# A change to a kernel

A Trainium2 kernel in Tile. Each change is traced through the code before it is run; then its result is given, and at the end why.

## The inputs

From the reference program:

~~~python
D_MODEL = 1024
BATCH = 1
SEQ = 256
DEPTH = 2
GRID_W = 64
CTX_LEN = 256
N_SUB = 3
N_MOD = 3 * N_SUB
D_FF = 2816
FFN_RES = 0.5
NORM_EPS = 1e-6
CHUNK = 128
D_A = 768
A_GROUPS = 6
A_GROUP_DIM = D_A // A_GROUPS
D_B = D_MODEL - D_A
S5_GROUP = 16
S5_GROUPS = D_B // S5_GROUP
S5_STATE = 64
N_DIR = 2
N_HEADS = 8
N_KV_HEADS = 2
HEAD_DIM = D_MODEL // N_HEADS
Q_PER_KV = N_HEADS // N_KV_HEADS
Q_DIM = N_HEADS * HEAD_DIM
KV_DIM = N_KV_HEADS * HEAD_DIM
ROPE_AXIS_DIM = HEAD_DIM // 2
ROPE_HALF = ROPE_AXIS_DIM // 2
ROPE_THETA = 10000.0
Q_BLOCK = 128
N_EVEN = (DEPTH + 1) // 2
N_ODD = DEPTH // 2
kernel_name = "hybrid_sgu_s5_gqa_prefix_dit_block"
~~~

The reference program's inputs, by name, type and shape:

~~~text
x: float32 [1, 256, 1024]
c: float32 [1, 1024]
ctx: float32 [1, 256, 1024]
c_ctx: float32 [1024]
w_mod: float32 [2, 1024, 9216]
b_mod: float32 [2, 9216]
norm_pre: float32 [2, 3, 1024]
norm_post: float32 [2, 3, 1024]
ffn_w_in: float32 [2, 2, 1024, 5632]
ffn_w_out: float32 [2, 2, 2816, 1024]
ab_w_in: float32 [1, 1024, 1792]
ab_w_out: float32 [1, 1024, 1024]
sgu_norm_g: float32 [1, 768]
sgu_w: float32 [1, 6, 128, 128]
sgu_b: float32 [1, 6, 128]
s5_lam_re: float32 [1, 2, 16, 64]
s5_lam_im: float32 [1, 2, 16, 64]
s5_log_step: float32 [1, 2, 16]
s5_b_re: float32 [1, 2, 16, 64, 16]
s5_b_im: float32 [1, 2, 16, 64, 16]
s5_c_re: float32 [1, 2, 16, 16, 64]
s5_c_im: float32 [1, 2, 16, 16, 64]
s5_d: float32 [1, 256]
s5_glu_w: float32 [1, 256, 256]
s5_glu_b: float32 [1, 256]
attn_w_qkv: float32 [1, 1024, 1536]
attn_w_out: float32 [1, 1024, 1024]
attn_q_norm: float32 [1, 128]
attn_k_norm: float32 [1, 128]
~~~

## The kernel

This version passes the check below. Parts that the changes do not touch are left out, as marked.

~~~python
import math
from contextlib import ExitStack
import numpy as np
import concourse.bacc as bacc
import concourse.bass as bass
import concourse.tile as tile
from concourse import mybir
from concourse.bass_utils import run_bass_kernel_spmd
F32 = mybir.dt.float32
F32R = mybir.dt.float32r
I32 = mybir.dt.int32
BF = mybir.dt.bfloat16
# ... lines 13 to 23 left out
def rev(t):
    st = t.ap[-1][0]
    return bass.AP(tensor=t.tensor, offset=t.offset + 63 * st,
                   ap=[list(x) for x in t.ap[:-1]] + [[64 * st, 2], [-st, 64]])
def two(t):
    return t.rearrange("p (a b) -> p a b", a=2)
class S5Prep:
    def __init__(self, K, pool, dram, small, d_bc):
        self.K, self.pool, self.sm = K, pool, small
        nc = K.nc
        self.dE = dram.tile([8, 128, 512], F32, name="dE")
        self.dP = dram.tile([8, 128, 1280], F32, name="dP")
        self.bc = pool.tile([128, 8, 2, 4, 16], F32, name="s5bc")
        self.d_bc = d_bc
# ... lines 38 to 44 left out
    def exp(self, dst, x):
        nc = self.K.nc
        V = self.K.nc.vector
# ... lines 48 to 50 left out
        V.tensor_scalar(n, xc, LOG2E, MAGIC, op0=ALU.mult, op1=ALU.add)
        V.tensor_scalar(n, n, MAGIC, None, op0=ALU.subtract)
        V.scalar_tensor_tensor(r, n, -LN2_HI, xc, op0=ALU.mult, op1=ALU.add)
        V.scalar_tensor_tensor(r, n, -LN2_LO, r, op0=ALU.mult, op1=ALU.add)
        V.tensor_scalar(self.n2, n, 127.0, None, op0=ALU.add)
        V.tensor_scalar(self.n2, self.n2, 23, None, op0=ALU.logical_shift_left)
        V.tensor_scalar(q, r, 1.0 / math.factorial(8), None, op0=ALU.mult)
        for i in range(7, 0, -1):
            V.scalar_tensor_tensor(q, q, 1.0 / math.factorial(i), r, op0=ALU.add, op1=ALU.mult)
        V.scalar_tensor_tensor(q, q, 1.0, self.n2.bitcast(F32), op0=ALU.add, op1=ALU.mult)
        V.scalar_tensor_tensor(dst, x, -87.0, q, op0=ALU.is_gt, op1=ALU.mult)
        self.nw = m
    def sincos(self, s, c, a):
        V = self.K.nc.vector
        m = self.nw
        n, r, h2, q, p = (self.new() for _ in range(5))
        V.tensor_scalar(n, a, 1.0 / TWO_PI, MAGIC, op0=ALU.mult, op1=ALU.add)
        V.tensor_scalar(n, n, MAGIC, None, op0=ALU.subtract)
        V.scalar_tensor_tensor(r, n, -C1, a, op0=ALU.mult, op1=ALU.add)
        V.scalar_tensor_tensor(r, n, -C2, r, op0=ALU.mult, op1=ALU.add)
        V.scalar_tensor_tensor(r, n, -C3, r, op0=ALU.mult, op1=ALU.add)
        V.tensor_scalar(r, r, 0.5, None, op0=ALU.mult)
        V.tensor_tensor(h2, r, r, op=ALU.mult)
        V.tensor_scalar(q, h2, 1.0 / math.factorial(13), None, op0=ALU.mult)
        V.tensor_scalar(p, h2, -1.0 / math.factorial(14), None, op0=ALU.mult)
        for i in range(12, 1, -2):
            sg = 1.0 if i % 4 == 0 else -1.0
            if i > 2:
                V.scalar_tensor_tensor(q, q, -sg / math.factorial(i - 1), h2, op0=ALU.add, op1=ALU.mult)
            V.scalar_tensor_tensor(p, p, sg / math.factorial(i), h2, op0=ALU.add, op1=ALU.mult)
        V.scalar_tensor_tensor(q, q, 1.0, r, op0=ALU.add, op1=ALU.mult)
        V.tensor_scalar(p, p, 1.0, None, op0=ALU.add)
        V.scalar_tensor_tensor(s, q, 2.0, p, op0=ALU.mult, op1=ALU.mult)
        V.scalar_tensor_tensor(c, q, -2.0, q, op0=ALU.mult, op1=ALU.mult)
        V.tensor_scalar(c, c, 1.0, None, op0=ALU.add)
        self.nw = m
    def cmul(self, ore, oim, are, aim, bre, bim):
        V = self.K.nc.vector
        m = self.nw
        t, u = self.new(), self.new()
        V.tensor_tensor(t, are, bre, op=ALU.mult)
        V.tensor_tensor(u, aim, bim, op=ALU.mult)
        V.tensor_tensor(t, t, u, op=ALU.subtract)
        V.tensor_tensor(u, are, bim, op=ALU.mult)
        V.tensor_tensor(oim, aim, bre, op=ALU.mult)
        V.tensor_tensor(oim, oim, u, op=ALU.add)
        V.tensor_copy(ore, t)
        self.nw = m
    def unit(self, re, im):
        V = self.K.nc.vector
        m = self.nw
        t, u = self.new(), self.new()
        V.tensor_tensor(t, re, re, op=ALU.mult)
        V.tensor_tensor(u, im, im, op=ALU.mult)
        V.tensor_tensor(t, t, u, op=ALU.add)
        V.tensor_scalar(t, t, -0.5, 1.5, op0=ALU.mult, op1=ALU.add)
        V.tensor_tensor(re, re, t, op=ALU.mult)
        V.tensor_tensor(im, im, t, op=ALU.mult)
        self.nw = m
    def small(self, r4):
        V = self.K.nc.vector
        pool = self.pool
        lre, lim, ls = self.sm[:, 0:16], self.sm[:, 16:32], self.sm[:, 32:48]
        dt, er, a, s, c = (self.new() for _ in range(5))
        self.exp(dt, ls)
        V.tensor_tensor(a, lre, dt, op=ALU.mult)
        self.exp(er, a)
        V.tensor_tensor(a, lim, dt, op=ALU.mult)
        self.sincos(s, c, a)
        V.tensor_tensor(r4, er, er, op=ALU.mult)
        V.tensor_tensor(r4, r4, r4, op=ALU.mult)
        LP = pool.tile([128, 2, 8, 2, 5], F32, name="s5lp")
        P = [(self.new(), self.new()) for _ in range(5)]
        V.memset(P[0][0], 1.0)
        V.memset(P[0][1], 0.0)
        V.tensor_tensor(P[1][0], er, c, op=ALU.mult)
        V.tensor_tensor(P[1][1], er, s, op=ALU.mult)
        for m in range(2, 5):
            self.cmul(*P[m], *P[m - 1], *P[1])
        def put(dst, src, i):
            for d in range(2):
                V.tensor_copy(dst[:, :, d, i[d]], src[:, d * 8:d * 8 + 8])
# ... lines 133 to 135 left out
        nre, den, wre, wim, t = (self.new() for _ in range(5))
        V.tensor_scalar(nre, P[1][0], -1.0, None, op0=ALU.add)
        V.tensor_tensor(den, lre, lre, op=ALU.mult)
        V.tensor_tensor(t, lim, lim, op=ALU.mult)
        V.tensor_tensor(den, den, t, op=ALU.add)
        V.reciprocal(den, den)
        V.tensor_tensor(wre, nre, lre, op=ALU.mult)
        V.tensor_tensor(t, P[1][1], lim, op=ALU.mult)
        V.tensor_tensor(wre, wre, t, op=ALU.add)
        V.tensor_tensor(wre, wre, den, op=ALU.mult)
        V.tensor_tensor(wim, P[1][1], lre, op=ALU.mult)
        V.tensor_tensor(t, nre, lim, op=ALU.mult)
        V.tensor_tensor(wim, wim, t, op=ALU.subtract)
        V.tensor_tensor(wim, wim, den, op=ALU.mult)
# ... lines 150 to 159 left out
        for _ in range(2):
            self.cmul(*self.ph, *self.ph, *self.ph)
            self.unit(*self.ph)
    def phasors(self):
        self.steps = [self.ph]
        for k in range(1, 7):
# ... lines 166 to 168 left out
            self.steps.append((br, bi))
    def table(self, d, q0, pool):
        G = self.K.nc.gpsimd
        E = self.E = pool.tile([128, 4, 2, 128], F32, name="s5E", tag="s5big", bufs=1)
        G.memset(E[:, :, 0, 0:1], 1.0)
        G.memset(E[:, :, 1, 0:1], 0.0)
        tmp = pool.tile([128, 2, 4, 64], F32, name="s5Et", tag="s5mid", bufs=1)
        for k in range(7):
            n = 1 << k
            i0 = d * 8 + q0
            b_r, b_i = (z[:, i0:i0 + 4].unsqueeze(2).to_broadcast([128, 4, n]) for z in self.steps[k])
            er, ei = E[:, :, 0, 0:n], E[:, :, 1, 0:n]
            t, u = tmp[:, 0, :, :n], tmp[:, 1, :, :n]
            G.tensor_tensor(t, er, b_r, op=ALU.mult)
            G.tensor_tensor(u, ei, b_i, op=ALU.mult)
            G.tensor_tensor(E[:, :, 0, n:2 * n], t, u, op=ALU.subtract)
            G.tensor_tensor(t, er, b_i, op=ALU.mult)
            G.tensor_tensor(u, ei, b_r, op=ALU.mult)
            G.tensor_tensor(E[:, :, 1, n:2 * n], t, u, op=ALU.add)
# ... lines 188 to 195 stand in the diff
        self.K.nc.gpsimd.memset(self.cz.rearrange("p a b -> p (a b)"), 0.0)
    def pair(self, q, pool):
        K = self.K
        nc = K.nc
        V = nc.vector
        bd, cz = self.bd, self.cz
        B = [self.bc[:, q, :, k, :] for k in range(4)]
        tb = pool.tile([128, 4, 2, 4, 16], F32, name="s5tb")
        tc_ = pool.tile([128, 4, 2, 5, 16], F32, name="s5tc")
        def prod(out, coef, mat, n):
            V.tensor_tensor(out, coef.unsqueeze(3).to_broadcast([128, 2, n, 16]),
                            mat.unsqueeze(2).to_broadcast([128, 2, n, 16]), op=ALU.mult)
# ... lines 208 to 218 left out
        for g in range(2):
            h = slice(64 * g, 64 * g + 64)
            for d in range(2):
                V.tensor_tensor(bd[h, 0, d, :, g, :], tb[h, 0, d], tb[h, 1, d], op=ALU.subtract)
                V.tensor_tensor(bd[h, 1, d, :, g, :], tb[h, 2, d], tb[h, 3, d], op=ALU.add)
                V.tensor_tensor(cd[h, 0, d, :, g, :], tc_[h, 0, d], tc_[h, 1, d], op=ALU.subtract)
                V.scalar_tensor_tensor(cd[h, 1, d, :, g, :], tc_[h, 2, d], -1.0, tc_[h, 3, d],
                                       op0=ALU.mult, op1=ALU.subtract)
    def pair_pe(self, q, pool):
        K = self.K
        nc = K.nc
        V = nc.vector
        bd, cz = self.bd, self.cz
        st = pool.tile([128, 640], F32, name="s5st")
        ps = K.ps("wbt")
        for d in range(2):
            for ri in range(2):
                nc.tensor.transpose(ps[:, (d * 2 + ri) * 128:(d * 2 + ri + 1) * 128],
                                    bd[:, ri, d].rearrange("p a b c -> p (a b c)"), K.ident)
        nc.scalar.activation(st[:, 0:512], ps, AF.Copy)
        pk = K.ps("kall")
# ... lines 240 to 250 left out
        V.scalar_tensor_tensor(T, K.ident, self.sm[:, 48 + q:49 + q], T, op0=ALU.mult, op1=ALU.add)
    def pair_out(self, q):
        nc = self.K.nc
        nc.sync.dma_start(self.dP[q, :, 0:640], self.st)
        nc.sync.dma_start(self.dP[q, :, 640:1280].rearrange("p (r x) -> p r x", r=2), self.cz[:, :, 96:416])
class S5Main:
    def __init__(self, K, pool, dE, dP, r4):
        self.K, self.pool, self.dE, self.dP, self.r4 = K, pool, dE, dP, r4
        nc = K.nc
# ... lines 260 to 262 left out
        for i in range(2):
            h = pool.tile([128, 2, 2, 128], F32, name=f"s5H{i}")
            nc.gpsimd.memset(h[:, :, :, 0:1], 0.0)
            self.H.append(h)
        self.par = {}
    def load(self, q):
        nc = self.K.nc
        w = self.pool.tile([128, 512], F32, name="s5w", bufs=2)
        e = self.pool.tile([128, 2, 2, 128], F32, name="s5e", bufs=2)
        p = self.pool.tile([128, 768], F32, name="s5p", bufs=3)
        nc.sync.dma_start(w, self.dP[q, :, 0:512])
        nc.sync.dma_start(e.rearrange("p a b c -> p (a b c)"), self.dE[q])
        nc.sync.dma_start(p, self.dP[q, :, 512:1280])
        self.par[q] = (w, e, p)
    def fill(self, mt, ps, s=None):
        nc = self.K.nc
        c0, nch = (0, 128) if s is None else (64 * s, 64)
        for qq in range(4):
            for j in range(4):
                src = ps[32 * qq:32 * qq + 32].rearrange("p (c j) -> p j c", j=4)[:, j]
                dst = self.u4[32 * j:32 * j + 32, 4 * mt + qq, c0:c0 + nch]
                nc.scalar.activation(dst, src, AF.Copy)
    def states(self, q):
        K = self.K
        nc = K.nc
        V, G = nc.vector, nc.gpsimd
        w, E, _ = self.par[q]
        u = self.u4[:, q]
        ps = K.ps("s5x")
# ... lines 292 to 302 left out
        for d in range(2):
            P = self.pool.tile([128, 2, 2, 128], F32, name="s5P", bufs=1)
            for k in range(2):
                V.tensor_tensor(P[:, k], X[:, d], E[:, d, k].unsqueeze(1).to_broadcast([128, 2, 128]),
                                op=ALU.mult)
            V.tensor_tensor(Xr[:, d, 0], P[:, 0, 0], P[:, 1, 1], op=ALU.subtract)
            V.tensor_tensor(Xr[:, d, 1], P[:, 0, 1], P[:, 1, 0], op=ALU.add)
            r = self.r4[:, d * 8 + q:d * 8 + q + 1].to_broadcast([128, 128])
            for ri in range(2):
                V.tensor_tensor_scan(Gs[:, d, ri], r, Xr[:, d, ri], 0.0, op0=ALU.mult, op1=ALU.add)
            Q = self.pool.tile([128, 2, 2, 128], F32, name="s5Q", bufs=1)
            for k in range(2):
                G.tensor_tensor(Q[:, k, :, 0:127], Gs[:, d, :, 0:127],
                                E[:, d, k, 0:127].unsqueeze(1).to_broadcast([128, 2, 127]), op=ALU.mult)
            G.tensor_tensor(H[:, d, 0, 1:128], Q[:, 0, 0, 0:127], Q[:, 1, 1, 0:127], op=ALU.add)
            G.tensor_tensor(H[:, d, 1, 1:128], Q[:, 0, 1, 0:127], Q[:, 1, 0, 0:127], op=ALU.subtract)
    def read_out(self, q):
        K = self.K
        nc = K.nc
        p = self.par.pop(q)[2]
        u = self.u4[:, q]
        H = self.H[q % 2]
        o = K.ps("s5yp")[:, 0:128]
# ... lines 326 to 335 left out
def host_s5(inp):
# ... lines 337 to 339 left out
    for i, n in enumerate(("s5_lam_re", "s5_lam_im")):
# ... lines 341 to 344 left out
    bc = np.empty((128, 8, 2, 4, 16), np.float32)
    for i, n in enumerate(("s5_b_re", "s5_b_im")):
        bc[:, :, :, i] = g(n).reshape(2, 8, 2, 64, 16).transpose(2, 3, 1, 0, 4).reshape(128, 8, 2, 16)
    for i, n in enumerate(("s5_c_re", "s5_c_im")):
        bc[:, :, :, 2 + i] = g(n).reshape(2, 8, 2, 16, 64).transpose(2, 4, 1, 0, 3).reshape(128, 8, 2, 16)
    return small, bc.reshape(128, 1024)
D, NT, FF = 1024, 4, 2816
# ... lines 352 to 355 left out
CTX, LAT = 0, 1
# ... lines 357 to 363 left out
class Kern:
    def __init__(self, tc, stack, I, out):
        self.tc, self.nc, self.I, self.out, self.stack = tc, tc.nc, I, out, stack
        self.mod_jobs = []
        self.chunks, self.order, self.next_load = {}, [], 0
    def setup(self):
        nc, tc, es, I = self.nc, self.tc, self.stack, self.I
        enter = es.enter_context
        self.per = enter(tc.tile_pool(name="per", bufs=1))
        self.wp = enter(tc.tile_pool(name="wp", bufs=2))
        self.tmp = enter(tc.tile_pool(name="tmp", bufs=2))
        self.psum = enter(tc.tile_pool(name="psum", bufs=8, space=PSUM))
        self.dram = enter(tc.tile_pool(name="dram", bufs=1, space=bass.MemoryType.DRAM))
        per = self.per
        self.x = per.tile([128, NT, D], F32, name="x")
        self.ccol = per.tile([128, 8, 2], F32, name="ccol")
        self.hhi = per.tile([128, 8, 512], F32R, name="hhi")
        self.hlo = per.tile([128, 8, 512], F32R, name="hlo")
# ... lines 382 to 389 left out
        self.junk_a = per.tile([128, 512], BF, name="junka")
# ... lines 391 to 399 left out
    def load_upto(self, n):
        nc = self.nc
        while self.next_load < min(n, len(self.order)):
            c = self.order[self.next_load]
            raw = self.wp.tile([128, 2048], F32, name="wraw", tag="wraw", bufs=2)
            self.mark_dma = nc.sync.dma_start(raw, self.I["wts"][c]).ins
            hi = self.wp.tile([128, 2048], F32R, name="whi", tag="whi", bufs=3)
            lo = self.wp.tile([128, 2048], F32R, name="wlo", tag="wlo", bufs=3)
            nc.scalar.activation(hi, raw, AF.Copy)
            nc.vector.tensor_tensor(lo, raw, hi.bitcast(F32), op=ALU.subtract)
            self.chunks[self.next_load] = (hi, lo)
            self.next_load += 1
    def chunk(self, ahead=2):
        i = self.used
        self.used += 1
        self.load_upto(i + 1 + ahead)
        return self.chunks.pop(i)
    used = 0
    def mod_queue(self, layer, idxs, streams):
        for idx in idxs:
# ... lines 420 to 425 stand in the diff
            self.mod_due -= 1
            if not self.mod_jobs:
                return
            layer, idx, dt, streams = self.mod_jobs.pop(0)
            t = self.wp.tile([128, D], F32, name="mraw", tag="mraw", bufs=2)
            nc.sync.dma_start(t, self.I["wmod"][layer, idx * 8 + dt])
            for s in streams:
                nc.vector.scalar_tensor_tensor(self.junk_v, t, 1.0, self.cond[:, s], op0=ALU.mult, op1=ALU.mult,
                                               accum_out=self.mod[:, layer, s, idx * 8 + dt:idx * 8 + dt + 1])
                if dt == 7:
                    m = self.mod[:, layer, s, idx * 8:idx * 8 + 8]
                    nc.vector.tensor_tensor(m, m, self.bmod[:, layer, idx * 8:idx * 8 + 8], op=ALU.add)
# ... lines 438 to 444 stand in the diff
        for s in streams:
            nc.vector.scalar_tensor_tensor(self.A[:, s], self.mod[:, layer, s, (3 * j + 1) * 8:(3 * j + 2) * 8], 1.0,
                                           self.gpre[:, layer, j], op0=ALU.add, op1=ALU.mult)
    def gate_rows(self, layer, j, weight, streams):
        nc = self.nc
        self.mods_need(layer, 3 * j + 2)
        gg = {}
        for s in streams:
            col = self.tmp.tile([128, 8], F32, name="ggc")
            nc.vector.scalar_tensor_tensor(col, self.mod[:, layer, s, (3 * j + 2) * 8:(3 * j + 3) * 8], weight,
                                           self.gpost[:, layer, j], op0=ALU.mult, op1=ALU.mult)
            g = self.tmp.tile([128, D], F32, name="gg", tag="gg", bufs=2)
            for h in range(2):
                p = self.ps("ggp")
                for k in range(4):
                    nc.tensor.transpose(p[:, k * 128:(k + 1) * 128],
                                        col[:, 4 * h + k:4 * h + k + 1].to_broadcast([128, 128]), self.ident)
# ... lines 462 to 464 left out
    def rstd(self, ms, n=1):
        nc = self.nc
        nc.gpsimd.tensor_scalar(ms, ms, EPS, None, op0=ALU.add)
        nc.gpsimd.tensor_tensor(ms, ms, self.mh[:, :n], op=ALU.pow)
    def post(self, t, y, gg):
        nc = self.nc
        ss = self.tmp.tile([128, 4], F32, name="ssy", bufs=4)
        for h in range(2):
            nc.scalar.activation(self.junk_a, y[h], AF.Square, scale=1.0 / 32.0, accum_out=ss[:, h:h + 1])
            nc.vector.tensor_tensor(y[h], y[h], gg[:, h * 512:(h + 1) * 512], op=ALU.mult)
        nc.vector.tensor_tensor(ss[:, 2:3], ss[:, 0:1], ss[:, 1:2], op=ALU.add)
        self.rstd(ss[:, 2:3])
        for h in range(2):
            sl = slice(h * 512, (h + 1) * 512)
            nc.vector.scalar_tensor_tensor(self.x[:, t, sl], y[h], ss[:, 2:3], self.x[:, t, sl],
                                           op0=ALU.mult, op1=ALU.add)
    def pre(self, t):
        nc = self.nc
        ss = self.tmp.tile([128, 4], F32, name="ssx", bufs=4)
        for h in range(2):
            nc.scalar.activation(self.junk_a, self.x[:, t, h * 512:(h + 1) * 512], AF.Square, scale=1.0 / 32.0,
                                 accum_out=ss[:, h:h + 1])
        nc.vector.tensor_tensor(ss[:, 2:3], ss[:, 0:1], ss[:, 1:2], op=ALU.add)
        self.rstd(ss[:, 2:3])
        xn = self.tmp.tile([128, D], F32, name="xn", bufs=2)
        nc.vector.tensor_scalar(xn, self.x[:, t], ss[:, 2:3], None, op0=ALU.mult)
        self.xn[t] = xn
    def pre_t(self, toks, layer, j):
        nc = self.nc
        s, nt = toks[0] // 2, len(toks)
        n = 128 * nt
        xn = [self.xn.pop(t) for t in toks]
        per = 512 // n
        for k0 in range(0, 8, per):
            p = self.ps("tp")
            for a in range(per):
                for b in range(nt):
                    nc.tensor.transpose(p[:, a * n + b * 128:a * n + (b + 1) * 128],
# ... lines 503 to 514 stand in the diff
            w1, w2 = hi[:, k, col:col + 128], lo[:, k, col:col + 128]
            nc.tensor.matmul(out, w1, self.hhi[:, k, sl], start=(k == 0), stop=False)
            nc.tensor.matmul(out, w1, self.hlo[:, k, sl], start=False, stop=False)
            nc.tensor.matmul(out, w2, self.hhi[:, k, sl], start=False, stop=(k == 7))
    def mm_a_stat(self, outs, ahi, alo, whi, wlo, first, last):
        nc = self.nc
        for i, o in enumerate(outs):
            nc.tensor.matmul(o, ahi, whi[i], start=first, stop=False)
# ... lines 523 to 529 stand in the diff
            for f in range(2):
                sl = slice(t * 128 - t0 + self.a_off, t * 128 - t0 + self.a_off + 128)
# ... lines 532 to 553 stand in the diff
    def boundary(self, layer, j, weight, streams, nxt):
        gg = self.gate_rows(layer, j, weight, streams)
        if nxt:
            self.scale_cols(*nxt)
        both = len(streams) == 2
        def finish(t, y):
            s = t // 2
            self.post(t, y, gg[s])
            if nxt is None:
                self.nc.sync.dma_start(self.out[(t - 2) * 128:(t - 1) * 128], self.x[:, t])
            elif s in nxt[2]:
                self.pre(t)
                if not both:
                    self.h_wait.append(([t], *nxt[:2]))
                elif t % 2:
                    self.h_wait.append(([t - 1, t], *nxt[:2]))
        return finish
    def h_ready(self):
        if self.h_wait:
            self.pre_t(*self.h_wait.pop(0))
    def ffn(self, layer, which, order, nxt, extra=None):
# ... lines 575 to 577 left out
        c0 = 0 if both else 256 * order[0]
        ntok = 256 * len(order)
        with tc.tile_pool(name="act", bufs=1, reuse_waits="tile") as ap:
            act = ap.tile([128, NF, ntok], F32, name="act")
            def swiglu(f, g, u, sl):
                a = act[:, f, sl.start - c0:sl.stop - c0]
                nc.scalar.activation(a, g, AF.Silu)
                self.mark = nc.vector.tensor_tensor(a, u, a, op=ALU.mult).ins
            def split(f, w, sl):
                n = sl.stop - sl.start
                p = self.ps("gu")
                self.mm_w_stat(p[:, 0:n], *w, 0, sl)
                self.mm_w_stat(p[:, n:2 * n], *w, 128, sl)
                swiglu(f, p[:, 0:n], p[:, n:2 * n], sl)
            def wv(ahead=2):
                return [p.rearrange("p (k n) -> p k n", k=8) for p in self.chunk(ahead)]
            def first():
                n = 256 if both else 128
# ... lines 596 to 609 stand in the diff
                if both:
                    g, u = self.ps("g"), self.ps("u")
                    self.mm_w_stat(g, *w, 0, sl)
                    self.mm_w_stat(u, *w, 128, sl)
                    swiglu(f, g, u, sl)
# ... lines 615 to 621 stand in the diff
                    first()
# ... lines 623 to 634 stand in the diff
                finish = self.boundary(layer, j, 0.5, sorted(order), nxt)
                def parts(c):
                    hi = fb.tile([128, 2, ntok], F32R, name="ahi")
                    lo = fb.tile([128, 2, ntok], F32R, name="alo")
                    src = act[:, 2 * c:2 * c + 2]
                    nc.scalar.activation(hi, src, AF.Copy)
                    nc.vector.tensor_tensor(lo, src, hi.bitcast(F32), op=ALU.subtract)
                    return hi, lo
                self.out_proj(N_FOUT, parts, [t for s in order for t in (2 * s, 2 * s + 1)], finish)
    def s5_prep(self, pool):
        pr = self.s5 = S5Prep(self, pool, self.dram, self.s5s, self.I["s5b"])
        self.nc.sync.dma_start(self.s5s, self.I["s5s"])
        pr.small(self.r4)
        pr.phasors()
        self.start()
        jobs = {}
        def at(f, job, *a):
# ... lines 652 to 664 stand in the diff
        V = nc.vector
        with tc.tile_pool(name="m0", bufs=1, reuse_waits="tile") as mp:
            S = S5Main(self, mp, self.s5.dE, self.s5.dP, self.r4)
            uT = mp.tile([128, 6, 512], F32, name="uT")
            wsT = mp.tile([128, 6, 128], F32, name="wsT")
            bsB = mp.tile([128, 6, 128], F32, name="bsB")
            sc = mp.tile([128, 8], F32, name="sgc")
            glw = mp.tile([128, 2, 256], F32, name="glw")
            nc.sync.dma_start(wsT.rearrange("p g t -> p (g t)"), I["sguw"])
            nc.sync.dma_start(bsB.rearrange("p g t -> p (g t)"), I["sgub"].to_broadcast([128, 768]))
            nc.sync.dma_start(sc, I["sgc"])
            nc.sync.dma_start(glw.rearrange("p k n -> p (k n)"), I["gluw"])
            def wv(ahead=2):
                return [p.rearrange("p (k n) -> p k n", k=8) for p in self.chunk(ahead)]
# ... lines 679 to 685 left out
            def value(b, w, t):
                if b not in vals:
                    vals[b] = (mp.tile([128, NT, 256], F32, name="vh", bufs=2),
                               mp.tile([128, NT, 2, 2], F32, name="mv", bufs=2),
                               mp.tile([128, 8], F32, name="rsv", bufs=2))
                vh, mv, rs = vals[b]
                o = self.ps("v")[:, 0:256]
                tok = slice(t * 128, t * 128 + 128)
                for k in range(8):
                    a1, a2 = self.hhi[:, k, tok], self.hlo[:, k, tok]
                    nc.tensor.matmul(o, a1, w[0][:, k], start=(k == 0), stop=False)
                    nc.tensor.matmul(o, a1, w[1][:, k], start=False, stop=False)
                    nc.tensor.matmul(o, a2, w[0][:, k], start=False, stop=(k == 7))
                nc.scalar.activation(vh[:, t], o, AF.Gelu_apprx_tanh)
                for g in range(2):
                    st = mp.tile([128, 6], F32, name="bst", bufs=4)
                    V.bn_stats(st, vh[:, t, g * 128:(g + 1) * 128])
                    V.bn_aggr(mv[:, t, g], st)
                if t % 2:
                    r = rs[:, 2 * t - 2:2 * t + 2]
                    V.tensor_copy(r.rearrange("p (t g) -> p t g", g=2), mv[:, t - 1:t + 1, :, 1])
                    self.rstd(r, 4)
                    for i in (t - 1, t):
                        for g in range(2):
                            v = vh[:, i, g * 128:(g + 1) * 128]
                            V.tensor_scalar(v, v, mv[:, i, g, 0:1], rs[:, 2 * i + g:2 * i + g + 1],
                                            op0=ALU.subtract, op1=ALU.mult)
            def mix(b):
                vh = vals.pop(b)[0]
                for g in range(2):
                    gg = 2 * b + g
                    p = self.ps("mix")
                    for t in range(NT):
                        nc.tensor.matmul(p[:, t * 128:(t + 1) * 128], vh[:, t, g * 128:(g + 1) * 128],
                                         wsT[:, gg], start=True, stop=True)
                    V.scalar_tensor_tensor(uT[:, gg].rearrange("p (n t) -> p n t", n=NT),
                                           p.rearrange("p (n t) -> p n t", n=NT), sc[:, gg:gg + 1],
                                           bsB[:, gg].unsqueeze(1).to_broadcast([128, NT, 128]),
                                           op0=ALU.mult, op1=ALU.add)
            def gate(g, w, a):
                p = self.ps("ug")
                self.mm_w_stat(p, *w, 128 * a, slice(0, 512))
                t = mp.tile([128, 512], F32, name="ug", bufs=2)
                nc.scalar.activation(t, p, AF.Gelu_apprx_tanh)
                V.tensor_tensor(uT[:, g], uT[:, g], t, op=ALU.mult)
            def slot(k):
                if 2 <= k < 10:
                    S.read_out(k - 2)
                if k < 8:
                    S.states(k)
# ... lines 736 to 742 stand in the diff
            self.h_ready()
            s5_in(w0, LAT)
            for t in (2, 3):
                value(0, w1, t)
            slot(0)
            k = 1
            for b in (1, 2):
                w = wv()
# ... lines 751 to 757 left out
            for b in range(3):
                w = wv()
# ... lines 760 to 766 left out
            finish = self.boundary(0, 1, 1.0, (CTX, LAT), nxt)
            def put(k, src):
                nc.scalar.activation(self.hhi[:, k], src, AF.Copy)
                V.tensor_tensor(self.hlo[:, k], src, self.hhi[:, k].bitcast(F32), op=ALU.subtract)
            for g in range(3):
                put(g, uT[:, g])
            for m in range(2):
                p = self.ps("glu")
                for k in range(2):
                    nc.tensor.matmul(p, glw[:, k, m * 128:(m + 1) * 128], S.yT[:, k], start=(k == 0), stop=(k == 1))
                yb = mp.tile([128, 512], F32, name="ug", bufs=2)
                nc.scalar.activation(yb, p, AF.Sigmoid, bias=sc[:, 6 + m:7 + m])
                V.tensor_tensor(yb, yb, S.yT[:, m], op=ALU.mult)
                put(6 + m, yb)
# ... lines 781 to 787 stand in the diff
        scale = 128 ** -0.5
        with tc.tile_pool(name="m1", bufs=1, reuse_waits="tile") as mp:
            rope = mp.tile([128, 2, 2, 128], F32, name="rope")
            nc.sync.dma_start(rope.rearrange("p a b c -> p (a b c)"), I["rope"])
            gB = mp.tile([128, 2, 128], F32, name="gB")
            nc.sync.dma_start(gB.rearrange("p a b -> p (a b)"), I["qkg"].to_broadcast([128, 256]))
            tab = mp.tile([128, 2, 2, 2, 128], F32, name="tab")
            for i in range(2):
                for t in range(2):
                    nc.gpsimd.tensor_tensor(tab[:, i, t, 0], rope[:, t, 0], gB[:, i], op=ALU.mult)
                    r = [z.rearrange("p (a h c) -> p a h c", a=2, h=2) for z in
                         (tab[:, i, t, 1], rope[:, t, 1], gB[:, i])]
                    for h in range(2):
                        nc.gpsimd.tensor_tensor(r[0][:, :, h], r[1][:, :, h], r[2][:, :, 1 - h], op=ALU.mult)
# ... lines 802 to 818 stand in the diff
                x5 = src.rearrange("p n (a h c) -> p n a h c", a=2, h=2)
# ... lines 820 to 830 stand in the diff
                    k = 2 * c + f
                    sl = slice(t * 128, t * 128 + 128)
                    self.mm_a_stat(qp[t], self.hhi[:, k, sl], self.hlo[:, k, sl],
                                   *[[p[:, f, h * 512:(h + 1) * 512] for h in range(2)] for p in w],
# ... lines 835 to 854 stand in the diff
                pt = pt.rearrange("p (h t) -> p h t", h=4)
                sl = (slice(None), slice(4 * h2, 4 * h2 + 4), slice((t - 2) * 128, (t - 1) * 128))
# ... lines 857 to 877 stand in the diff
                n = kn.pop(t)
                tok = slice(t * 128, t * 128 + 128)
                pt = self.ps("kt")
                for h in range(2):
                    nc.tensor.transpose(pt[:, h * 128:(h + 1) * 128], n[:, h], self.ident)
# ... lines 883 to 889 stand in the diff
            kv_mm(3)
            q_t(3, 0)
            k_t(2)
# ... lines 893 to 899 stand in the diff
            probs, PTs = {}, {}
            def scores(h):
                kv = h // 4
                for t in range(2):
                    p = self.ps("s")
                    q1, q2 = (z[:, h, t * 128:(t + 1) * 128] for z in qT)
                    nc.tensor.matmul(p, q1, kT[0][:, kv], start=True, stop=False)
                    nc.tensor.matmul(p, q1, kT[1][:, kv], start=False, stop=False)
# ... lines 908 to 916 stand in the diff
            def probs_t(h):
                PT = [mp.tile([128, NT, 256], F32R, name=f"PT{i}", bufs=2) for i in range(2)]
                for t in range(2):
                    pr = probs.pop((h, t))
                    pt = self.ps("pt")
                    for c in range(4):
                        nc.tensor.transpose(pt[:, c * 128:(c + 1) * 128], pr[:, c * 128:(c + 1) * 128], self.ident)
                    pt = pt.rearrange("p (c t) -> p c t", c=4)
                    sl = slice(t * 128, (t + 1) * 128)
                    nc.scalar.activation(PT[0][:, :, sl], pt, AF.Copy)
                    V.tensor_tensor(PT[1][:, :, sl], pt, PT[0][:, :, sl].bitcast(F32), op=ALU.subtract)
                PTs[h] = PT
            def attend(h):
                kv = h // 4
                PT = PTs.pop(h)
# ... lines 932 to 937 left out
                nc.scalar.activation(self.hhi[:, h, 256:512], o, AF.Copy)
                V.tensor_tensor(self.hlo[:, h, 256:512], o, self.hhi[:, h, 256:512].bitcast(F32), op=ALU.subtract)
# ... lines 940 to 947 left out
            self.out_proj(4, lambda c: (self.hhi[:, 2 * c:2 * c + 2], self.hlo[:, 2 * c:2 * c + 2]),
                          (2, 3), finish)
            self.a_off = 0
    def build(self):
        nc, I = self.nc, self.I
        self.setup()
        both = (CTX, LAT)
        for i in range(4):
            self.need(list(range(i * CH_FFN, (i + 1) * CH_FFN)))
            if i == 0:
                self.need(list(range(CH_ABIN, CH_QKV)))
            if i == 2:
                self.need(list(range(CH_QKV, N_CH)))
        self.xn, self.h_wait = {}, []
        with self.tc.manual_schedule(engines={mybir.EngineType.PE, mybir.EngineType.Pool}):
            self.mod_rate = 2
            self.ffn(0, 0, both, (0, 1, both), extra=self.s5_prep)
            self.mod_rate = 1.5
# ... lines 966 to 970 left out
    def start(self):
        nc, I = self.nc, self.I
        both = (CTX, LAT)
        nc.sync.dma_start(self.ccol.rearrange("p k s -> p (k s)"), I["ccol"])
        for i in range(2):
            nc.sync.dma_start(self.cond[:, i], I["c"][i:i + 1].to_broadcast([128, D]))
        nc.sync.dma_start(self.cols, I["cols"])
        nc.sync.dma_start(self.ident, I["ident"])
        nc.scalar.activation(self.ccol, self.ccol, AF.Silu)
        for i in range(2):
            nc.scalar.activation(self.cond[:, i], self.cond[:, i], AF.Silu)
        self.mod_queue(0, (0,), both)
        rows = [self.ps("sc"), self.ps("sc")]
# ... lines 984 to 990 stand in the diff
                    nc.tensor.matmul(rows[h][0:2], self.ccol[:, k], w[:, a * 1024 + h * 512:a * 1024 + (h + 1) * 512],
                                     start=(k == 0), stop=(k == 7))
            nc.sync.dma_start(self.x[:, c], I["x"][c * 128:(c + 1) * 128])
        self.load_upto(1)
        for t in (0, 1):
            self.pre(t)
        r = self.tmp.tile([128, D], F32, name="scr", tag="gg", bufs=2)
# ... lines 998 to 1002 left out
        for s in both:
            nc.vector.tensor_tensor(self.mod[:, 0, s, 8:16], p[:, s:16:2], self.bmod[:, 0, 8:16], op=ALU.add)
# ... lines 1005 to 1008 left out
        self.h_wait.append(([0, 1], 0, 0))
# ... lines 1010 to 1012 left out
        self.h_wait.append(([2, 3], 0, 0))
def host(inp):
# ... lines 1015 to 1019 left out
    for i in range(4):
        w1, w2 = f["ffn_w_in"][i // 2, i % 2], f["ffn_w_out"][i // 2, i % 2]
        for n in range(NF):
            put(i * CH_FFN + n, w1, range(8), np.r_[n * 128:n * 128 + 128, FF + n * 128:FF + n * 128 + 128])
        for n in range(NF // 2):
            put(i * CH_FFN + NF + n, w2, range(2 * n, 2 * n + 2), slice(None))
    w = f["ab_w_in"][0]
    for n, c in enumerate((1536, 768, 1024, 1280, 0, 256, 512)):
# ... lines 1028 to 1054 left out
    ss = np.stack([-sin, sin], axis=2).reshape(2, 128, 1, 128)
    d["rope"] = np.concatenate([cc, ss], axis=2).transpose(1, 0, 2, 3).reshape(128, 512).astype(np.float32)
    d["qkg"] = np.concatenate([f["attn_q_norm"][0], f["attn_k_norm"][0]])[None]
    return {k: A(v) for k, v in d.items()}
def kernel(**inputs):
    arrays = host(inputs)
    nc = bacc.Bacc("TRN2", target_bir_lowering=False, num_devices=1, dynamic_dma_scratch_size=1024)
    I = {k: nc.dram_tensor(k, v.shape, mybir.dt.from_np(v.dtype), kind="ExternalInput").ap()
# ... lines 1063 to 1068 left out
~~~

## The check

Each version is built for the chip and then run in the instruction-level simulator with its race detector on. The run must end, and the outputs must be finite and agree with the reference within bounds. A version can fail by a data race, a semaphore race, a deadlock, NaN or inf, wrong values, a read of memory that it has not written, or a refusal by the build. The simulator fills memory that was never written with NaN and refuses most reads of bytes that still belong to an earlier tile. Tile gives a tile its slot at its first write; tiles of one tag take their slots in the order in which the code first writes them, while other ready work may be reordered; a deadlock over slots is found when the kernel is built.

## Change 1, to the kernel above

~~~diff
--- before.py
+++ after.py
@@ -188,8 +188,9 @@
     def table_out(self, d, q0):
         self.K.nc.sync.dma_start(self.dE[q0:q0 + 4, :, d * 256:(d + 1) * 256].rearrange("q p x -> p q x"),
                                  self.E.rearrange("p q r s -> p q (r s)"))
+    def load(self):
+        self.K.nc.sync.dma_start(self.bc.rearrange("p a b c d -> p (a b c d)"), self.d_bc)
     def zero(self, pool):
-        self.K.nc.sync.dma_start(self.bc.rearrange("p a b c d -> p (a b c d)"), self.d_bc)
         self.bd = pool.tile([128, 2, 2, 4, 2, 16], F32, name="s5bd", tag="s5mid", bufs=1)
         self.cz = pool.tile([128, 2, 512], F32, name="s5cz", tag="s5big", bufs=1)
         self.K.nc.gpsimd.memset(self.bd.rearrange("p a b c d e -> p (a b c d e)"), 0.0)
@@ -420,6 +421,9 @@
             for dt in range(8):
                 self.mod_jobs.append((layer, idx, dt, streams))
     def mods(self, n):
+        with self.tc.issue_after(self.mark):
+            self.mods_now(n)
+    def mods_now(self, n):
         nc = self.nc
         self.mod_due += n
         while self.mod_due >= 1:
@@ -438,7 +442,7 @@
     def mods_need(self, layer, idx):
         while self.mod_jobs and self.mod_jobs[0][:2] <= (layer, idx):
             self.mod_due = 0
-            self.mods(1)
+            self.mods_now(1)
     def scale_cols(self, layer, j, streams):
         nc = self.nc
         self.mods_need(layer, 3 * j + 1)
@@ -503,12 +507,13 @@
                                         xn[b][:, (k0 + a) * 128:(k0 + a + 1) * 128], self.ident)
             for a in range(per):
                 k = k0 + a
-                h32 = self.tmp.tile([128, 256], F32, name="h32", bufs=2)[:, :n]
+                h32 = self.tmp.tile([128, 256], F32, name="h32", bufs=3)[:, :n]
                 sl = (slice(None), k, slice(toks[0] * 128, toks[0] * 128 + n))
                 nc.scalar.activation(h32, p[:, a * n:(a + 1) * n], AF.Identity, scale=self.A[:, s, k:k + 1],
                                      bias=self.mod[:, layer, s, 24 * j + k:24 * j + k + 1])
                 nc.vector.tensor_copy(self.hhi[sl], h32)
-                nc.gpsimd.tensor_tensor(self.hlo[sl], h32, self.hhi[sl].bitcast(F32), op=ALU.subtract)
+                eng = nc.vector if k % 2 else nc.gpsimd
+                eng.tensor_tensor(self.hlo[sl], h32, self.hhi[sl].bitcast(F32), op=ALU.subtract)
     def mm_w_stat(self, out, hi, lo, col, sl):
         nc = self.nc
         for k in range(8):
@@ -523,7 +528,7 @@
             nc.tensor.matmul(o, ahi, wlo[i], start=False, stop=False)
         for i, o in enumerate(outs):
             nc.tensor.matmul(o, alo, whi[i], start=False, stop=last)
-    def out_proj(self, n_chunks, parts, toks, finish, tail=2):
+    def out_proj(self, n_chunks, parts, toks, finish, tail=3):
         y = {t: [self.ps("y"), self.ps("y")] for t in toks}
         t0 = min(toks) * 128
         def do(c, w, a, t):
@@ -532,22 +537,30 @@
                 halves = [[p[:, f, h * 512:(h + 1) * 512] for h in range(2)] for p in w]
                 self.mm_a_stat(y[t], a[0][:, f, sl], a[1][:, f, sl], *halves,
                                first=(c == 0 and f == 0), last=(c == n_chunks - 1 and f == 1))
-        held = []
+        n0 = n_chunks - tail
+        held = {}
         for c in range(n_chunks):
-            w = [p.rearrange("p (f d) -> p f d", f=2) for p in self.chunk(1 if c >= n_chunks - tail else 2)]
+            w = [p.rearrange("p (f d) -> p f d", f=2) for p in self.chunk(min(2, n_chunks - 1 - c))]
             a = parts(c)
-            if c < n_chunks - tail:
+            if c < n0:
                 for t in toks:
                     do(c, w, a, t)
                 self.mods(self.mod_rate)
             else:
-                held.append((c, w, a))
-        for i, t in enumerate(toks):
-            for n, h in enumerate(held):
-                do(*h, t)
-                if i == 3 and n == 0:
+                held[c] = (c, w, a)
+        for i, t in enumerate(toks[:2]):
+            for c in range(n0, n_chunks):
+                do(*held[c], t)
+            finish(t, y[t])
+        for c in range(n0, n_chunks):
+            for t in toks[2:]:
+                do(*held[c], t)
+                if c == n_chunks - 1:
+                    finish(t, y[t])
+            if toks[2:] and c < n_chunks - 1:
+                self.load_upto(self.used + 1 + c - n0)
+                if c == n_chunks - 2:
                     self.h_ready()
-            finish(t, y[t])
     a_off = 0
     mod_rate = 1.5
     mod_due = 0
@@ -596,14 +609,16 @@
                 c = c0
                 if not both:
                     self.h_ready()
-                w = [wv(1), wv(1)]
+                w = [wv(0), wv(0)]
                 for i in range(2):
                     if i:
                         self.h_ready()
-                    for f in range(2):
+                    for f in range(3):
+                        if f == len(w):
+                            w.append(wv(0))
                         split(f, w[f], slice(c, c + n))
                     c += n
-                self.mods(2 * self.mod_rate)
+                self.mods(3 * self.mod_rate)
             def rest(f):
                 w = wv()
                 sl = slice(c0, c0 + ntok)
@@ -615,7 +630,7 @@
                 else:
                     split(f, w, sl)
                 self.mods(self.mod_rate)
-            f = 2
+            f = 3
             if extra:
                 with tc.tile_pool(name="extra", bufs=1, reuse_waits="tile") as ep:
                     jobs = extra(ep)
@@ -623,12 +638,12 @@
                     while f in jobs or f < max(jobs):
                         rest(f)
                         with tc.issue_after(self.mark), tc.issue_after(self.mark_dma):
-                            for job, a in sorted(jobs.get(f, []), key=lambda j: j[0].__name__ == "pair"):
+                            for job, a in sorted(jobs.get(f, []), key=lambda j: j[0].__name__ in ("pair", "table", "zero")):
                                 job(*a)
                         f += 1
             else:
                 first()
-            with tc.tile_pool(name="fb", bufs=2, reuse_waits="tile") as fb:
+            with tc.tile_pool(name="fb", bufs=3, reuse_waits="tile") as fb:
                 while f < NF:
                     rest(f)
                     f += 1
@@ -652,13 +667,14 @@
             jobs.setdefault(f, []).append((job, a))
         for i in range(4):
             d, q0 = i // 2, 4 * (i % 2)
-            at(2 + i, pr.table, d, q0, pool)
-            at(4 + i, pr.table_out, d, q0)
-        at(8, pr.zero, pool)
+            at(3 + 2 * i, pr.table, d, q0, pool)
+            at(5 + 2 * i, pr.table_out, d, q0)
+        at(3, pr.load)
+        at(11, pr.zero, pool)
         for q in range(8):
-            at(9 + 3 * q // 2, pr.pair, q, pool)
-            at(10 + 3 * q // 2, pr.pair_pe, q, pool)
-            at(10 + 3 * q // 2, pr.pair_out, q)
+            at(12 + q, pr.pair, q, pool)
+            at(13 + q, pr.pair_pe, q, pool)
+            at(13 + q, pr.pair_out, q)
         return jobs
     def mixer0(self, nxt):
         nc, tc, I = self.nc, self.tc, self.I
@@ -736,7 +752,7 @@
                     if k < 7:
                         S.load(k + 1)
             S.load(0)
-            w0, w1 = wv(1), wv(1)
+            w0, w1 = wv(0), wv(1)
             s5_in(w0, CTX)
             for t in (0, 1):
                 value(0, w1, t)
@@ -781,7 +797,7 @@
             for g in range(3, 6):
                 put(g, uT[:, g])
             self.out_proj(4, lambda c: (self.hhi[:, 2 * c:2 * c + 2], self.hlo[:, 2 * c:2 * c + 2]),
-                          range(NT), finish)
+                          list(range(NT)), finish)
     def mixer1(self, nxt):
         nc, tc, I = self.nc, self.tc, self.I
         V = nc.vector
@@ -802,17 +818,19 @@
             kT = [mp.tile([128, 2, 512], F32R, name=f"kT{i}") for i in range(2)]
             qT = [mp.tile([128, 8, 256], F32R, name=f"qT{i}") for i in range(2)]
             vv = [mp.tile([128, NT, 256], F32R, name=f"v{i}") for i in range(2)]
+            def squares(ss, p, n):
+                for h in range(n):
+                    nc.scalar.activation(self.junk_a[:, :128], p[:, h * 128:(h + 1) * 128], AF.Square,
+                                         scale=128 ** -0.5, accum_out=ss[:, h:h + 1])
             def normed(name, p, n):
                 o = mp.tile([128, 4, 128], F32, name=name, tag="w2", bufs=7)[:, :n]
                 ss = mp.tile([128, 4], F32, name="ssh", bufs=3)
-                for h in range(n):
-                    nc.scalar.activation(self.junk_a[:, :128], p[:, h * 128:(h + 1) * 128], AF.Square,
-                                         scale=128 ** -0.5, accum_out=ss[:, h:h + 1])
+                squares(ss, p, n)
                 self.rstd(ss[:, :n], n)
                 V.tensor_tensor(o, p.rearrange("p (h d) -> p h d", h=n),
                                 ss[:, :n].unsqueeze(2).to_broadcast([128, n, 128]), op=ALU.mult)
                 return o
-            def roped(src, i, t, n):
+            def roped(out, src, i, t, n):
                 a = mp.tile([128, 4, 128], F32, name="ra", tag="w2", bufs=7)[:, :n]
                 b = mp.tile([128, 4, 128], F32, name="rb", tag="w2", bufs=7)[:, :n]
                 V.tensor_tensor(a, src, tab[:, i, t, 0].unsqueeze(1).to_broadcast([128, n, 128]), op=ALU.mult)
@@ -820,11 +838,9 @@
                 b5 = b.rearrange("p n (a h c) -> p n a h c", a=2, h=2)
                 s4 = tab[:, i, t, 1].rearrange("p (a h c) -> p a h c", a=2, h=2)
                 for h in range(2):
-                    for ax in range(2):
-                        V.tensor_tensor(b5[:, :, ax, h], x5[:, :, ax, 1 - h],
-                                        s4[:, ax, h].unsqueeze(1).to_broadcast([128, n, 32]), op=ALU.mult)
-                V.tensor_tensor(src, a, b, op=ALU.add)
-                return src
+                    V.tensor_tensor(b5[:, :, :, h], x5[:, :, :, 1 - h],
+                                    s4[:, :, h].unsqueeze(1).to_broadcast([128, n, 2, 32]), op=ALU.mult)
+                V.tensor_tensor(out, a, b, op=ALU.add)
             qp = {t: [self.ps("q"), self.ps("q")] for t in (2, 3)}
             def q_part(c, w, t):
                 for f in range(2):
@@ -835,20 +851,25 @@
                                    first=(k == 0), last=(k == 7))
             def q_chunk(ahead=2):
                 return [p.rearrange("p (f d) -> p f d", f=2) for p in self.chunk(ahead)]
+            rq = mp.tile([128, 2, 8], F32, name="rq")
             for c in range(2):
                 w = q_chunk()
                 for t in (2, 3):
                     q_part(c, w, t)
-            w = [q_chunk(1), q_chunk(1)]
+            w = [q_chunk(1), q_chunk(0)]
             qn = {}
             for t in (2, 3):
                 for c in range(2):
                     q_part(2 + c, w[c], t)
                 for h2 in range(2):
-                    qn[t, h2] = normed("qn", qp[t][h2], 4)
+                    q = qn[t, h2] = mp.tile([128, 4, 128], F32, name="qn", tag="w2", bufs=7)
+                    roped(q, qp[t][h2].rearrange("p (h d) -> p h d", h=4), 0, t - 2, 4)
+                    squares(rq[:, t - 2, 4 * h2:4 * h2 + 4], qp[t][h2], 4)
+                self.rstd(rq[:, t - 2], 8)
+                nc.gpsimd.tensor_scalar(rq[:, t - 2], rq[:, t - 2], scale, None, op0=ALU.mult)
             self.h_ready()
             def q_t(t, h2):
-                r = roped(qn.pop((t, h2)), 0, t - 2, 4)
+                r = qn.pop((t, h2))
                 pt = self.ps("qt")
                 for h in range(4):
                     nc.tensor.transpose(pt[:, h * 128:(h + 1) * 128], r[:, h], self.ident)
@@ -857,21 +878,22 @@
                 nc.scalar.activation(qT[0][sl], pt, AF.Copy)
                 V.tensor_tensor(qT[1][sl], pt, qT[0][sl].bitcast(F32), op=ALU.subtract)
             kn = {}
-            def kv_mm(t):
+            def kv_mm(t, parts=((0, 512),)):
                 p = self.ps("kv")
                 tok = slice(t * 128, t * 128 + 128)
-                for k in range(8):
-                    a1, a2 = self.hhi[:, k, tok], self.hlo[:, k, tok]
-                    w1, w2 = w[k // 4][0][:, k % 4], w[k // 4][1][:, k % 4]
-                    nc.tensor.matmul(p, a1, w1, start=(k == 0), stop=False)
-                    nc.tensor.matmul(p, a1, w2, start=False, stop=False)
-                    nc.tensor.matmul(p, a2, w1, start=False, stop=(k == 7))
-                n = normed("kn", p[:, 0:256], 2)
-                if t >= 2:
-                    n = roped(n, 1, t - 2, 2)
-                else:
-                    V.tensor_tensor(n, n, gB[:, 1].unsqueeze(1).to_broadcast([128, 2, 128]), op=ALU.mult)
-                kn[t] = n
+                for c0, c1 in parts:
+                    for k in range(8):
+                        a1, a2 = self.hhi[:, k, tok], self.hlo[:, k, tok]
+                        w1, w2 = w[k // 4][0][:, k % 4, c0:c1], w[k // 4][1][:, k % 4, c0:c1]
+                        nc.tensor.matmul(p[:, c0:c1], a1, w1, start=(k == 0), stop=False)
+                        nc.tensor.matmul(p[:, c0:c1], a1, w2, start=False, stop=False)
+                        nc.tensor.matmul(p[:, c0:c1], a2, w1, start=False, stop=(k == 7))
+                    if c0 == 0:
+                        n = kn[t] = normed("kn", p[:, 0:256], 2)
+                        if t >= 2:
+                            roped(n, n, 1, t - 2, 2)
+                        else:
+                            V.tensor_tensor(n, n, gB[:, 1].unsqueeze(1).to_broadcast([128, 2, 128]), op=ALU.mult)
                 nc.scalar.activation(vv[0][:, t], p[:, 256:512], AF.Copy)
                 V.tensor_tensor(vv[1][:, t], p[:, 256:512], vv[0][:, t].bitcast(F32), op=ALU.subtract)
             def k_t(t):
@@ -883,7 +905,7 @@
                 pt = pt[:, 0:256].rearrange("p (h t) -> p h t", h=2)
                 nc.scalar.activation(kT[0][:, :, tok], pt, AF.Copy)
                 V.tensor_tensor(kT[1][:, :, tok], pt, kT[0][:, :, tok].bitcast(F32), op=ALU.subtract)
-            w = [[p.rearrange("p (k n) -> p k n", k=4) for p in self.chunk(1)] for _ in range(2)]
+            w = [[p.rearrange("p (k n) -> p k n", k=4) for p in self.chunk(a)] for a in (1, 0)]
             kv_mm(2)
             q_t(2, 0)
             q_t(2, 1)
@@ -893,7 +915,7 @@
             kv_mm(0)
             q_t(3, 1)
             k_t(3)
-            kv_mm(1)
+            kv_mm(1, ((0, 256), (256, 512)))
             k_t(0)
             finish = self.boundary(1, 1, 1.0, (LAT,), nxt)
             k_t(1)
@@ -908,9 +930,9 @@
                     nc.tensor.matmul(p, q2, kT[0][:, kv], start=False, stop=True)
                     mx = mp.tile([128, 4], F32, name="mx", bufs=4)
                     V.tensor_reduce(mx[:, 0:1], p, axis=mybir.AxisListType.X, op=ALU.max)
-                    V.tensor_scalar(mx[:, 1:2], mx[:, 0:1], -scale, None, op0=ALU.mult)
+                    V.tensor_scalar(mx[:, 1:2], mx[:, 0:1], rq[:, t, h:h + 1], -1.0, op0=ALU.mult, op1=ALU.mult)
                     pr = mp.tile([128, 4, 128], F32, name="pr", tag="w2", bufs=7).rearrange("p a b -> p (a b)")
-                    nc.scalar.activation(pr, p, AF.Exp, bias=mx[:, 1:2], scale=scale, accum_out=mx[:, 2:3])
+                    nc.scalar.activation(pr, p, AF.Exp, bias=mx[:, 1:2], scale=rq[:, t, h:h + 1], accum_out=mx[:, 2:3])
                     V.reciprocal(mx[:, 3:4], mx[:, 2:3])
                     nc.gpsimd.tensor_scalar(pr, pr, mx[:, 3:4], None, op0=ALU.mult)
                     probs[h, t] = pr
@@ -984,7 +1006,7 @@
         for c in range(4):
             w = self.wp.tile([128, 2048], F32, name="wraw", tag="wraw", bufs=2)
             nc.sync.dma_start(w, I["wsc"][c])
-            self.mods(2)
+            self.mods_now(2)
             for a in range(2):
                 k = 2 * c + a
                 for h in range(2):
~~~

### Trace

1. Hunks in order.
 - `load` is split from `zero`; it fills `bc` from `d_bc`.
 - `mods` wraps `mods_now` in `issue_after(self.mark)`; `mods_need` and `start` call `mods_now`.
 - `h32` gets 3 buffers; odd k writes `hlo` on Vector.
 - `out_proj`: tail 3, `held` is a dict, the last two tokens run chunk-outer, with `load_upto` and `h_ready` between.
 - `first` covers three f, and `f = 3` follows; sort key and `fb` bufs=3 change.
 - The job table moves; `wv(0), wv(1)`; `list(range(NT))`.
 - mixer1: `squares`, `roped(out, ...)`, `rq`, split `kv_mm`, `scores` scaled by `rq`.

2. S5 jobs. f=3: `load`, `table` 0. f=5: `table_out` 0, `table` 1. f=7 and f=9 repeat this. f=11: `table_out` 3, `zero`. f=12: `pair` 0. f=13: `pair_pe` 0, `pair_out` 0, `pair` 1. f=20: `pair_pe` 7, `pair_out` 7. Could `table` 1 replace `self.E` before `table_out` 0 reads it? The key makes "table" sort last, so `table_out` is traced first. `zero` takes the `s5big` slot after `table_out` 3. `bc` is written at f=3, before `pair` at 12. max(jobs)=20 is below NF=22, and starting at 3 skips no job.

3. `mods`. Is `self.mark` set at its first use? `start` runs before any `swiglu` and now calls `mods_now`; `mods_need` also calls `mods_now`. `first` calls `mods` after its `split` calls, each of which sets `self.mark`. The mark always precedes the constrained instructions, so the added edges point backward and by themselves close no cycle.

4. Weight slots (whi and wlo have 3). In `out_proj`, n=4: n0=1. After c=0, chunks 0,1,2 are loaded. c=1 uses ahead 2 and loads 3 into the slot of 0, whose matmuls are already traced. c=2 and c=3 load nothing new. Held: 1,2,3. After c=1 for tokens 2,3, `load_upto(self.used + 1)` takes the slot of 1, whose four token passes are done. After c=2, `used + 2` takes the slot of 2. With n=11, n0=8, the same. With two tokens `toks[2:]` is empty and nothing loads early.
 `first`: `wv(0), wv(0)`, then a third inside the i=0 pass: three chunks, three slots, all read again at i=1; `rest(3)` loads three more only after that. mixer0 holds w0, w1 plus one ahead. mixer1 q: `q_chunk(1), q_chunk(0)` holds 2 and 3; kv chunks 4 and 5 come after both are read. No cycle.

5. `held` parts. `fb` now has 3 slots of ahi and alo, for exactly three held chunks; c=n0 reuses the slot of c=n0-3, already consumed. In the mixers the parts are slices of `hhi`. Can `h_ready` overwrite activations that are still needed? In mixer0 it runs after c=2 and writes columns 0:256 for tokens 0,1, whose last matmuls preceded `finish`. The remaining c=3 matmuls read columns 256:512. Disjoint.
 PSUM: y takes 8 banks; finishing tokens 0 and 1 frees four, which the `tp` tiles can take. `xn` 0 and 1 are transposed before `pre(2)` needs a slot. One `h_ready` per four-token call, as before, and the second token's `finish` has already queued the pair.

6. `hlo` on Vector: SBUF inputs `h32` and `hhi`, F32R output, a form Vector already executes in `load_upto`. Three `h32` slots add 1024 bytes.

7. Space. `fb` grows by 8192: act 45056 + fb 24576 = 69632. The m1 pool has rope 2048, gB 1024, tab 4096, kT 8192, qT 16384, vv 8192, w2 14336, PT 16384 = 70656 before small tiles, and it was already admitted, so `fb` sets no new peak. m1 itself grows by `rq` 64 and the shared `h32` 1024. Shared parts: wp 73728; tmp about 19776; x, hhi, hlo 49152; ccol, cond, junka and the small tables about 12300. With 2048 assumed for `junk_v` that is about 157000, with m1 about 228000. Against 229376 less the 1024 scratch = 228352 this is tight. Several allocations are in left-out lines, so the total cannot be formed; a refusal remains possible.

8. `rq`. `squares` writes `rq[:, t-2, 4*h2+h]` for all 8 columns before `self.rstd(rq[:, t - 2], 8)`. That reads `self.mh[:, :8]`; every printed earlier call used n of 4 or less. The width of `mh` is in left-out lines, so this is the second open point. If wide enough, rq = scale·(mean+eps)^-0.5.

9. Mathematics. RoPE with tab is linear per head, so the positive factor per token and head can move past the scores. `scores` uses bias = max·rq·(-1) and scale = rq[:, t, h]; the softmax matches. Head index 4*h2+h matches the `qT` slices. Pointer then immediate in `tensor_scalar` is legal, and the Trainium skill's ScalarE page gives ACTIVATE a per-partition scale operand.

10. `roped`. Old loops over ax and h; the new output `b5[:, :, :, h]` is [128,n,2,32], input `x5[:, :, :, 1 - h]` likewise, table `s4[:, :, h]` is [128,2,32] broadcast over n. Three free dims: `prod` already uses [128,2,n,16]. Only one PSUM operand, `src`. For k, out and src are the same tile, but `src` is last read before the final add.

11. w2, 7 slots. First writes run a,b,q four times; four q held leaves three. `kv_mm(2)`: kn, a, b makes seven. `q_t(2,0)` and `q_t(2,1)` free two before `kv_mm(3)`. No wait depends on a later transpose.

12. Split `kv_mm(1)`: columns 0:256 finish with stop at k=7, then 256:512 starts in the same bank. The Trainium skill's PSUM page says `first_mm` clears bits, not data, so the closed first group survives. `normed` reads the bank between; same-bank ordering makes PE wait for ACT and Vector, whose Pool `rstd` depends on nothing later on PE. No cycle.

13. Weighing. Slots, job order and arithmetic close. The riskiest new access is `h_ready` rewriting `hhi` amid the tail, closed by `sl = (slice(None), k, slice(toks[0] * 128, toks[0] * 128 + n))` against columns 256:512 still read. Unseen `mh` width and tight space could yield a refusal. The forecast is a pass.

Verdict before the run: it passes the check (chance of passing: 77 in 100).

### Result

The version passed the check.

## Why change 1 passed

A near version deadlocked:

~~~text
DeadlockException: Deadlock detected!
Tile ggc_6969 (needed by I-6970, InstTensorScalarPtr from kernel.py::458) is waiting for a slot of tag 'ggc' (without tag= or offset=, a tile's tag is its name) of pool 'tmp' (bufs=2); all of that tag's slots are held by ggc_4931, ggc_4946.
Tile ahi_3356 (needed by I-3358, InstActivation from kernel.py::655) is waiting for a slot of tag 'ahi' (without tag= or offset=, a tile's tag is its name) of pool 'fb' (bufs=2); all of that tag's slots are held by ahi_3348, ahi_3352.
[cut]
~~~

From that version to this one:

~~~diff
--- before.py
+++ after.py
@@ -644,5 +644,5 @@
             else:
                 first()
-            with tc.tile_pool(name="fb", bufs=2, reuse_waits="tile") as fb:
+            with tc.tile_pool(name="fb", bufs=3, reuse_waits="tile") as fb:
                 while f < NF:
                     rest(f)
~~~

The tightest new place is `fb`. With `tail=3`, `out_proj` calls `parts(c)` for the last three chunks and keeps each result in `held`. The first matmuls of `for c in range(n0, n_chunks): do(*held[c], t)` for token 0 need all three `ahi`/`alo` pairs, while the first held pair is still read by later tokens. Three pairs must therefore be live together, and `bufs=3` gives exactly three slots per tag. Chunk n0 takes the slot of chunk n0-3, whose matmuls are already traced.

The near version differs only in `bufs=2`. Its message shows `ahi_3356` waiting while both slots are held by `ahi_3348` and `ahi_3352`. Likely these are the three held chunks. The third needs the first released, but the first's last reader comes in PE order after a matmul that needs the third, and `manual_schedule` names PE, so its order is kept. The `ggc` wait is likely a consequence: the transposes in `gate_rows` that release `col` stand behind the blocked matmuls.

The rule comes from the code's order and the message: a tag needs as many slots as tiles live at once. The build stopped, so no program reached a chip.

The trace in hindsight. Step 5 decided it: "`fb` now has 3 slots of ahi and alo, for exactly three held chunks", matching `tail=3`. Step 13 names `h_ready` as the riskiest access instead; the near run shows the slot count was the edge. The recount agrees: `fb` 3 × 8192 = 24576, `act` 45056, m1 70656 before small tiles, 7 slots of `w2` at most in use. Steps 7 and 8 rested on left-out lines, the total space and the width of `mh`; the pass settles that the space fits and that `self.mh[:, :8]` was accepted.

To carry over. When a change holds more chunks back so that a token-outer loop reads them all, count the tiles live before the first one's last reader and compare that with `bufs` of every tag they use, weights and split activations alike.
